# A change to a kernel

A Trainium2 kernel in Tile for eight cores. Each change is traced through the code before it is run; then its result is given, and at the end why.

## The inputs

From the reference program:

~~~python
D_MODEL = 1024
BATCH = 1
SEQ = 1024
DEPTH = 1
CHUNK = 64
D_POOL = D_MODEL // 2
POOL_WINDOWS = (2, 4, 8, 16)
POOL_GROUPS = len(POOL_WINDOWS)
POOL_GC = D_POOL // POOL_GROUPS
D_MLSTM = D_MODEL // 2
N_HEADS = 4
HEAD_DIM = D_MLSTM // N_HEADS
CONV_K = 4
N_GROUPS = 4
EXPERTS_PER_GROUP = 8
N_EXPERTS = N_GROUPS * EXPERTS_PER_GROUP
TOP_K = 2
D_EXPERT = D_MODEL // 2
MOE_BLOCK = 128
EPS = 1e-6
SPLIT_SIZES = (D_POOL, D_MLSTM, D_MLSTM, D_MLSTM, D_MLSTM, N_HEADS, N_HEADS, D_MODEL, D_MODEL)
N_IN = sum(SPLIT_SIZES)
kernel_name = "hybrid_pool_mlstm_hmoe_block"
_drawn_inputs = setup_float32
def setup_float32(seed: int = 0) -> dict:
    key = jax.random.key(0)
    ks = jax.random.split(key, 24)
    nrm = jax.random.normal
    f32 = jnp.float32
    x = nrm(ks[0], (BATCH, SEQ, D_MODEL), f32)
    g_mix = 1.0 + 0.1 * nrm(ks[1], (DEPTH, D_MODEL), f32)
    w_in = nrm(ks[2], (DEPTH, D_MODEL, N_IN), f32) * D_MODEL ** -0.5
    b_i = 0.1 * nrm(ks[3], (DEPTH, N_HEADS), f32)
    b_f = jnp.linspace(3.0, 6.0, N_HEADS, dtype=f32)[None] + 0.1 * nrm(ks[4], (DEPTH, N_HEADS), f32)
    b_if = jnp.concatenate([b_i, b_f], axis=-1)
    conv_q = nrm(ks[5], (DEPTH, CONV_K, D_MLSTM), f32) * CONV_K ** -0.5
    conv_k = nrm(ks[6], (DEPTH, CONV_K, D_MLSTM), f32) * CONV_K ** -0.5
    g_head = 1.0 + 0.1 * nrm(ks[7], (DEPTH, D_MLSTM), f32)
    w_pool = nrm(ks[8], (DEPTH, POOL_GROUPS, POOL_GC, POOL_GC), f32) * POOL_GC ** -0.5
    pool_scale = 1.0 + 0.1 * nrm(ks[9], (DEPTH, D_POOL), f32)
    w_br_a = nrm(ks[10], (DEPTH, D_POOL, D_MODEL), f32) * D_POOL ** -0.5
    w_br_b = nrm(ks[11], (DEPTH, D_MLSTM, D_MODEL), f32) * D_MLSTM ** -0.5
    w_out = nrm(ks[12], (DEPTH, D_MODEL, D_MODEL), f32) * D_MODEL ** -0.5
    g_ffn = 1.0 + 0.1 * nrm(ks[13], (DEPTH, D_MODEL), f32)
    w_rg = nrm(ks[14], (DEPTH, D_MODEL, N_GROUPS), f32) * D_MODEL ** -0.5
    b_rg = 0.01 * nrm(ks[15], (DEPTH, N_GROUPS), f32)
    w_re = nrm(ks[16], (DEPTH, D_MODEL, N_EXPERTS), f32) * D_MODEL ** -0.5
    b_re = 0.01 * nrm(ks[17], (DEPTH, N_EXPERTS), f32)
    w_e_gate = nrm(ks[18], (DEPTH, N_EXPERTS, D_MODEL, D_EXPERT), f32) * D_MODEL ** -0.5
    w_e_up = nrm(ks[19], (DEPTH, N_EXPERTS, D_MODEL, D_EXPERT), f32) * D_MODEL ** -0.5
    w_e_down = nrm(ks[20], (DEPTH, N_EXPERTS, D_EXPERT, D_MODEL), f32) * D_EXPERT ** -0.5
    g_final = 1.0 + 0.1 * nrm(ks[21], (D_MODEL,), f32)
    return {"x": x, "g_mix": g_mix, "w_in": w_in, "b_if": b_if, "conv_q": conv_q,
            "conv_k": conv_k, "g_head": g_head, "w_pool": w_pool, "pool_scale": pool_scale,
            "w_br_a": w_br_a, "w_br_b": w_br_b, "w_out": w_out, "g_ffn": g_ffn,
            "w_rg": w_rg, "b_rg": b_rg, "w_re": w_re, "b_re": b_re, "w_e_gate": w_e_gate,
            "w_e_up": w_e_up, "w_e_down": w_e_down, "g_final": g_final}
def setup_float32(seed=0):
    import zlib
    import numpy as np
    out = dict(_drawn_inputs(seed))
    spreads = {}
    factors = {'b_rg': 42.114, 'b_re': 6.237}
    for name, (base, spread) in spreads.items():
        noise = np.random.default_rng([zlib.crc32(name.encode()), seed]).standard_normal(out[name].shape)
        drawn = base * np.exp(spread * noise) if base else spread * noise
        out[name] = __import__('jax').numpy.asarray(drawn.astype(out[name].dtype))
    for name, factor in factors.items():
        out[name] = (out[name] * factor).astype(out[name].dtype)
    return out
def setup_inputs():
    return {k: jnp.asarray(v).astype(jnp.bfloat16) for k, v in setup_float32(0).items()}
~~~

## The kernel

This version passes the check below. Parts that the changes do not touch are left out, as marked.

~~~python
import numpy as np
import ml_dtypes
import concourse.bass as bass
import concourse.tile as tile
from concourse import mybir
from concourse.kernels.custom_comms import mesh
BF = mybir.dt.bfloat16
F32 = mybir.dt.float32
I32 = mybir.dt.int32
U32 = mybir.dt.uint32
ALU = mybir.AluOpType
ACTF = mybir.ActivationFunctionType
AX = mybir.AxisListType
GROUPS = [list(range(8))]
NEG = -1.0e30
EPS = 1e-6
KSC = 128 ** -0.5
WINS = (2, 4, 8, 16)
def input_shard_spec():
    return {}
def _tables():
    p = np.arange(128)
    ident = np.eye(128, dtype=np.float32)
    su = (p[:, None] < p[None, :]).astype(np.float32)
    ones = np.ones((128, 128), np.float32)
    iota1 = np.broadcast_to(p[None, :] + 1.0, (128, 128)).astype(np.float32)
    maskneg = np.where(p[:, None] <= p[None, :], 0.0, NEG).astype(np.float32)
    rd = np.zeros((128, 8, 4, 5), np.float32)
    rd[..., 0] = p[:, None, None]
    rd[..., 1] = np.arange(8)[None, :, None]
    rd[..., 2] = 1.0
    cb = np.concatenate([ident, su, ones, iota1, maskneg, rd.reshape(128, 160)], axis=1)
    band = np.zeros((8, 128, 4, 128), np.float32)
    bandh = np.zeros((8, 16, 4, 128), np.float32)
    for c in range(8):
# ... lines 36 to 59 left out
    return (cb.astype(bf), band.reshape(8, 128, 512).astype(bf),
            bandh.reshape(8, 16, 512).astype(bf), pc, cf)
_DBG = None
def kernel(tc, ins, outs):
    nc = tc.nc
    out = outs[0]
    V, S, T, GP, SY = nc.vector, nc.scalar, nc.tensor, nc.gpsimd, nc.sync
# ... lines 67 to 72 left out
    def dbg(name, ap):
        if _DBG is not None and name in _DBG:
            d = nc.dram_tensor("dbg_" + name, list(ap.shape), ap.dtype)
            SY.dma_start(out=d[tuple(slice(None) for _ in ap.shape)], in_=ap)
    Hd = nc.dram_tensor("h_all", [1024, 1024], BF)
    Hm = nc.dram_tensor("h_mine", [128, 1024], BF)
    Yd = nc.dram_tensor("y_part", [1024, 1024], BF)
    pid = SY.partition_id()
    pidm = SY.snap((pid + 7) % 8, min_val=0, max_val=7)
    with (
# ... lines 83 to 87 left out
    ):
        def bank(shape, dt=F32):
            return ps.tile(shape, dt, tag="b", name="bk")
        xt = act.tile([128, 1024], BF, name="xt")
        xh = wk.tile([16, 1024], BF, tag="s2", bufs=6, name="xh")
        SY.dma_start(out=xt[:], in_=ins["x"][0, bass.ds(pid * 128, 128), :])
        SY.dma_start(out=xh[:], in_=ins["x"][0, bass.ds(pidm * 128 + 112, 16), :])
        cb = cst.tile([128, 800], BF, name="cb")
        S.dma_start(out=cb[:], in_=t_cb[:, :])
        ident, su, ones = cb[:, 0:128], cb[:, 128:256], cb[:, 256:384]
        iota1, maskneg = cb[:, 384:512], cb[:, 512:640]
        rd = cb[:, 640:800].rearrange("p (t g c) -> p t g c", t=8, g=4)
        rows = cst.tile([44, 128], BF, name="rows")
        S.dma_start(out=rows[0:16, :], in_=ins["conv_q"][0].rearrange("j (h c) -> (j h) c", c=128))
        S.dma_start(out=rows[16:32, :], in_=ins["conv_k"][0].rearrange("j (h c) -> (j h) c", c=128))
        S.dma_start(out=rows[32:40, :], in_=ins["g_mix"][0].rearrange("(k c) -> k c", c=128))
        S.dma_start(out=rows[40:44, :], in_=ins["pool_scale"][0].rearrange("(k c) -> k c", c=128))
        cf = cst.tile([128, 672], F32, name="cf")
        S.dma_start(out=cf[:], in_=t_cf[:, :])
        identf = cf[:, 0:128]
        sel = cf[0:4, 128:640].rearrange("p (h m) -> p h m", h=4)
        scan01 = cf[:, 640:672]
        pc = cst.tile([128, 20], F32, name="pc")
        SY.dma_start(out=pc[:], in_=t_pc[bass.ds(pid, 1), :, :].rearrange("a p c -> (a p) c"))
        wif = cst.tile([128, 8, 8], BF, name="wif")
        win = ins["w_in"][0].rearrange("(k p) n -> p k n", p=128)
        SY.dma_start(out=wif[:], in_=win[:, :, 2560:2568])
        bif = cst.tile([4, 2], BF, name="bif")
        S.dma_start(out=bif[:], in_=ins["b_if"][0].rearrange("(a h) -> h a", a=2))
        def wtile(src, eng=SY, n=512, k=8):
            t = wp.tile([128, k, n], BF, tag="w8", name="w8")
            eng.dma_start(out=t[:], in_=src)
            return t
        diag = act.tile([128, 32, 128], BF, tag="gd", name="diag")
# ... lines 122 to 125 left out
        band = cst.tile([128, 4, 128], BF, name="band")
        SY.dma_start(out=band[:], in_=t_band[bass.ds(pid, 1), :, :].rearrange("a p (g t) -> (a p) g t", g=4))
        bandh = cst.tile([16, 4, 128], BF, name="bandh")
        SY.dma_start(out=bandh[:], in_=t_bandh[bass.ds(pid, 1), :, :].rearrange("a p (g t) -> (a p) g t", g=4))
        wpool = cst.tile([128, 4, 128], BF, name="wpool")
        SY.dma_start(out=wpool[:], in_=ins["w_pool"][0].rearrange("g c d -> c g d"))
        wo = wtile(win[:, :, 2048:2560])
        ghB = cst.tile([128, 512], BF, name="ghB")
        SY.dma_start(out=ghB[:], in_=ins["g_head"][0:1, :].broadcast_to([128, 512]))
# ... lines 135 to 139 left out
        gfB = cst.tile([128, 1024], BF, name="gfB")
        SY.dma_start(out=gfB[:], in_=ins["g_ffn"][0:1, :].broadcast_to([128, 1024]))
        V.tensor_scalar(out=gfB[:], in0=gfB[:], scalar1=32.0, scalar2=None, op0=ALU.mult)
        gnB = cst.tile([128, 1024], BF, name="gnB")
        SY.dma_start(out=gnB[:], in_=ins["g_final"][:].unsqueeze(0).broadcast_to([128, 1024]))
        V.tensor_scalar(out=gnB[:], in0=gnB[:], scalar1=32.0, scalar2=None, op0=ALU.mult)
        brB = cst.tile([128, 36], BF, name="brB")
        SY.dma_start(out=brB[:, 0:4], in_=ins["b_rg"][0:1, :].broadcast_to([128, 4]))
        SY.dma_start(out=brB[:, 4:36], in_=ins["b_re"][0:1, :].broadcast_to([128, 32]))
        wr = cst.tile([128, 8, 36], BF, name="wr")
        SY.dma_start(out=wr[:, :, 0:4], in_=ins["w_rg"][0].rearrange("(k p) n -> p k n", p=128))
        SY.dma_start(out=wr[:, :, 4:36], in_=ins["w_re"][0].rearrange("(k p) n -> p k n", p=128))
        zt = wk.tile([128, 1024], BF, tag="s2", bufs=6, name="zt")
        GP.memset(zt[:], 0.0)
        for i in range(8):
            SY.dma_start(out=Yd[i * 128:(i + 1) * 128, :], in_=zt[:])
        weg = ins["w_e_gate"][0].rearrange("(g c) (k p) f -> c g p k f", c=8, p=128)
        weu = ins["w_e_up"][0].rearrange("(g c) (k p) f -> c g p k f", c=8, p=128)
        wed = ins["w_e_down"][0].rearrange("(g c) (k p) f -> c g p k f", c=8, p=128)
        ewt = []
        def load_expert(g):
            a = wtile(weg[bass.ds(pid, 1), g].rearrange("c p k f -> (c p) k f"))
            b = wtile(weu[bass.ds(pid, 1), g].rearrange("c p k f -> (c p) k f"))
            c = wtile(wed[bass.ds(pid, 1), g].rearrange("c p k f -> (c p) k f"), n=1024, k=4)
            ewt.append((a, b, c))
        colT = bank([128, 44], BF)
        T.transpose(colT[:], rows[:], ident[0:44, 0:44])
        col = cst.tile([128, 44], F32, name="col")
        V.tensor_copy(out=col[:], in_=colT[:])
# ... lines 169 to 171 left out
        sq = wk.tile([128, 1024], BF, tag="s2", bufs=6, name="sq")
        ss = act.tile([128, 2], F32, name="ss")
        S.activation(out=sq[:], in_=xt[:], func=ACTF.Square, accum_out=ss[:, 0:1])
        sqh = wk.tile([16, 1024], BF, tag="s2", bufs=6, name="sqh")
        S.activation(out=sqh[:], in_=xh[:], func=ACTF.Square, accum_out=ss[0:16, 1:2])
        rst = act.tile([128, 2], F32, name="rst")
        mh = cst.tile([128, 4], F32, name="mh")
        V.memset(mh[:], -0.5)
        def rstd_of(o, i):
            n = i.shape[0]
            V.tensor_scalar(out=o, in0=i, scalar1=1024.0 * EPS, scalar2=None, op0=ALU.add)
            GP.tensor_tensor(out=o, in0=o, in1=mh[0:n, 0:1], op=ALU.pow)
        rstd_of(rst[:, 0:1], ss[:, 0:1])
        rstd_of(rst[0:16, 1:2], ss[0:16, 1:2])
        hb = wk.tile([128, 1024], BF, tag="s2", bufs=6, name="hb")
        V.tensor_scalar(out=hb[:], in0=xt[:], scalar1=rst[:, 0:1], scalar2=32.0, op0=ALU.mult, op1=ALU.mult)
        hh = wk.tile([16, 1024], BF, tag="s2", bufs=6, name="hh")
        V.tensor_scalar(out=hh[:], in0=xh[:], scalar1=rst[0:16, 1:2], scalar2=pc[0:16, 0:1], op0=ALU.mult, op1=ALU.mult)
        hT = act.tile([128, 8, 144], BF, name="hT")
# ... lines 191 to 207 left out
        biff = act.tile([4, 2], F32, name="biff")
        V.tensor_copy(out=biff[:], in_=bif[:])
        G4 = wk.tile([4, 8, 128], F32, tag="f1024", name="G4")
        ig, fg, nf, lf, bc, aa, AA, nA = [G4[:, i, :] for i in range(8)]
        wl = nf
        V.tensor_scalar(out=fg, in0=gp_[:, 1, :], scalar1=biff[:, 1:2], scalar2=None, op0=ALU.add)
        V.tensor_scalar(out=ig, in0=gp_[:, 0, :], scalar1=biff[:, 0:1], scalar2=None, op0=ALU.add)
        V.scalar_tensor_tensor(out=nf, in0=fg, scalar=-1.0, in1=fg, op0=ALU.mult, op1=ALU.min)
        S.activation(out=nf, in_=nf, func=ACTF.Exp)
        S.activation(out=nf, in_=nf, func=ACTF.Ln, bias=1.0)
        V.scalar_tensor_tensor(out=lf, in0=fg, scalar=0.0, in1=nf, op0=ALU.min, op1=ALU.subtract)
        one4 = act.tile([4, 128], F32, name="one4")
        V.memset(one4[:], 1.0)
        V.tensor_tensor_scan(out=bc, data0=one4[:], data1=lf, initial=0.0, op0=ALU.mult, op1=ALU.add)
        V.tensor_tensor(out=aa, in0=ig, in1=bc, op=ALU.subtract)
        V.tensor_tensor_scan(out=AA, data0=aa, data1=aa, initial=NEG, op0=ALU.max, op1=ALU.max)
        V.tensor_scalar(out=nA, in0=AA, scalar1=-1.0, scalar2=None, op0=ALU.mult)
        st4 = act.tile([4, 4], F32, name="st4")
        V.tensor_copy(out=st4[:, 0:1], in_=bc[:, 127:128])
        V.tensor_tensor(out=st4[:, 1:2], in0=bc[:, 127:128], in1=AA[:, 127:128], op=ALU.add)
        V.tensor_scalar(out=st4[:, 2:3], in0=nA[:, 127:128], scalar1=float(np.log(KSC)), scalar2=None, op0=ALU.add)
        S.activation(out=wl, in_=aa, func=ACTF.Exp, bias=st4[:, 2:3])
# ... lines 230 to 232 left out
        cols = act.tile([128, 16], F32, name="cols")
        V.tensor_copy(out=cols[:], in_=cps[:])
# ... lines 235 to 238 left out
        E = act.tile([128, 4, 128], F32, name="E")
        for h in range(4):
            V.scalar_tensor_tensor(out=E[:, h, :], in0=nAb[:, h, :], scalar=a_c[:, h:h + 1], in1=maskneg, op0=ALU.add, op1=ALU.add)
        S.activation(out=E[:].rearrange("p h t -> p (h t)"), in_=E[:].rearrange("p h t -> p (h t)"), func=ACTF.Exp)
        d8 = act.tile([4, 8], F32, name="d8")
        V.tensor_scalar(out=d8[:, 0:4], in0=identf[0:4, 0:4], scalar1=st4[:, 0:1], scalar2=None, op0=ALU.mult)
        V.tensor_scalar(out=d8[:, 4:8], in0=identf[0:4, 0:4], scalar1=st4[:, 1:2], scalar2=None, op0=ALU.mult)
# ... lines 246 to 248 left out
        payf = act.tile([128, 266], F32, name="payf")
        pay = payf[:, 0:258].bitcast(BF)
        V.tensor_copy(out=payf[:, 258:266], in_=sps[:])
        qkT = []
        for qi, w in enumerate((wq, wk_)):
            zz = act.tile([128, 4, 144], BF, name=f"zz{qi}")
# ... lines 255 to 268 left out
            th = wk.tile([128, 512], F32, tag="th", name="th")
            S.activation(out=th[:], in_=cp[:].rearrange("p h t -> p (h t)"), func=ACTF.Tanh)
            qt = act.tile([128, 4, 128], BF, name=f"qT{qi}")
# ... lines 272 to 277 left out
        vx = act.tile([128, 4, 129], BF, name="vx")
        V.memset(vx[:, :, 128:129], 1.0)
        S.copy(out=vx[:, :, 0:128], in_=vp[:].rearrange("p (h e) -> p h e", h=4))
# ... lines 281 to 283 left out
        kw = act.tile([128, 4, 128], BF, name="kw")
# ... lines 285 to 295 left out
        gathf = act.tile([128, 8, 266], F32, tag="gd", name="gath")
        mesh.tile_mesh_allgather_device(tc, gathf[:], payf[:], "R p f -> S p R f", replica_groups=GROUPS)
        for g in range(2):
            load_expert(g)
# ... lines 300 to 302 left out
        st = act.tile([128, 4, 128], BF, name="st")
        V.scalar_tensor_tensor(out=st[:].rearrange("p h t -> p (h t)"), in0=sp[:].rearrange("p h t -> p (h t)"), scalar=KSC, in1=E[:].rearrange("p h t -> p (h t)"), op0=ALU.mult, op1=ALU.mult)
        loc = act.tile([128, 4, 129], F32, name="loc")
# ... lines 306 to 320 left out
        ub = act.tile([128, 512], BF, name="ub")
        S.copy(out=ub[:], in_=up[:])
        uhb = act.tile([16, 512], BF, name="uhb")
        S.copy(out=uhb[:], in_=uhp[:])
# ... lines 325 to 328 left out
        dT = act.tile([128, 4, 128], BF, name="dT")
        V.tensor_copy(out=dT[:], in_=dp[:])
# ... lines 331 to 333 left out
        ypT = act.tile([128, 4, 128], BF, name="ypT")
# ... lines 335 to 339 left out
        og = act.tile([128, 512], F32, name="og")
        S.activation(out=og[:], in_=op[:], func=ACTF.Tanh, scale=0.5)
        V.scalar_tensor_tensor(out=og[:], in0=og[:], scalar=1.0, in1=ghB[:], op0=ALU.add, op1=ALU.mult)
        tg = act.tile([128, 2, 1024], BF, name="tg")
# ... lines 344 to 349 left out
        ma = wk.tile([128, 1024], F32, tag="f1024", name="ma")
# ... lines 351 to 357 left out
        blm = act.tile([128, 4, 8], F32, name="blm")
        Bj = act.tile([128, 4, 8], F32, name="Bj")
        amj = act.tile([128, 4, 8], F32, name="amj")
        jm = pc[:, 1:9].unsqueeze(1).broadcast_to([128, 4, 8])
        jn = pc[:, 9:17].unsqueeze(1).broadcast_to([128, 4, 8])
        V.tensor_tensor(out=blm[:], in0=stg[:, :, 0:4].rearrange("p j h -> p h j"), in1=jm, op=ALU.mult)
        V.tensor_tensor(out=amj[:], in0=stg[:, :, 4:8].rearrange("p j h -> p h j"), in1=jn, op=ALU.add)
        V.tensor_tensor_scan(out=Bj[:].rearrange("p h j -> p (h j)"), data0=scan01, data1=blm[:].rearrange("p h j -> p (h j)"), initial=0.0, op0=ALU.mult, op1=ALU.add)
        V.tensor_tensor(out=amj[:], in0=amj[:], in1=Bj[:], op=ALU.subtract)
        mx = act.tile([128, 8], F32, name="mx")
        V.tensor_reduce(out=mx[:, 0:4], in_=amj[:], axis=AX.X, op=ALU.max)
        V.tensor_scalar(out=mx[:, 0:4], in0=mx[:, 0:4], scalar1=0.0, scalar2=None, op0=ALU.max)
        mp = act.tile([128, 4], F32, name="mp")
        V.tensor_tensor(out=mp[:], in0=mx[:, 0:4], in1=Bj[:, :, 7], op=ALU.add)
        V.tensor_tensor(out=amj[:], in0=amj[:], in1=mx[:, 0:4].unsqueeze(2).broadcast_to([128, 4, 8]), op=ALU.subtract)
        sj = act.tile([128, 4, 8], F32, name="sj")
        S.activation(out=sj[:].rearrange("p h j -> p (h j)"), in_=amj[:].rearrange("p h j -> p (h j)"), func=ACTF.Exp)
        sm = act.tile([128, 8, 4], F32, name="sm")
# ... lines 376 to 381 left out
        num = act.tile([128, 4, 129], F32, name="num")
        mv = act.tile([128, 4, 2], F32, name="mv")
        for hp in range(2):
            ips = [bank([128, 129]) for _ in range(2)]
            for j in range(2):
                h = hp * 2 + j
                for c in range(7):
                    sc = wk.tile([128, 129], BF, tag="sc", bufs=8, name="sc")
# ... lines 390 to 395 left out
                ti = wk.tile([128, 129], F32, tag="ti", name="ti")
                S.activation(out=ti[:], in_=ips[j][:], func=ACTF.Copy, scale=wi[:, h:h + 1])
                V.scalar_tensor_tensor(out=num[:, h, :], in0=loc[:, h, :], scalar=rl[:, h:h + 1], in1=ti[:], op0=ALU.mult, op1=ALU.add)
                bs = wk.tile([128, 6], F32, tag="bs", name="bs")
# ... lines 400 to 407 left out
        hm = act.tile([128, 512], BF, name="hm")
        for h in range(4):
            hn = wk.tile([128, 128], F32, tag="hn", name="hn")
            V.tensor_scalar(out=hn[:], in0=num[:, h, 0:128], scalar1=mv[:, h, 0:1], scalar2=rs_[:, h:h + 1], op0=ALU.subtract, op1=ALU.mult)
            V.tensor_tensor(out=hm[:, h * 128:(h + 1) * 128], in0=hn[:], in1=og[:, h * 128:(h + 1) * 128], op=ALU.mult)
        dbg("hm", hm[:])
# ... lines 414 to 416 left out
        hmT = act.tile([128, 4, 128], BF, name="hmT")
        V.tensor_copy(out=hmT[:, 0:2, :], in_=hmp[:, 0:2, :])
        S.copy(out=hmT[:, 2:4, :], in_=hmp[:, 2:4, :])
        mg = wk.tile([128, 1024], BF, tag="s2", bufs=6, name="mg")
        mT = wk.tile([128, 8, 128], BF, tag="s2", bufs=6, name="mT")
        for i in range(2):
# ... lines 423 to 426 left out
            mb = wk.tile([128, 512], F32, tag="th", name="mb")
# ... lines 428 to 433 left out
        x1 = act.tile([128, 1024], F32, name="x1")
        ss2 = act.tile([128, 4], F32, name="ss2")
        for i in range(2):
# ... lines 437 to 441 left out
            sq2 = wk.tile([128, 512], F32, tag="th", name="sq2")
            S.activation(out=sq2[:], in_=x1[:, sl], func=ACTF.Square, accum_out=ss2[:, i:i + 1])
        dbg("x1", x1[:])
        for g in range(2, 4):
            load_expert(g)
        V.tensor_tensor(out=ss2[:, 2:3], in0=ss2[:, 0:1], in1=ss2[:, 1:2], op=ALU.add)
        rstd_of(ss2[:, 3:4], ss2[:, 2:3])
        h2 = wk.tile([128, 1024], F32, tag="f1024", name="h2")
        hhi = wk.tile([128, 1024], BF, tag="s2", bufs=6, name="hhi")
        hlo = wk.tile([128, 1024], BF, tag="s2", bufs=6, name="hlo")
        V.scalar_tensor_tensor(out=h2[:], in0=x1[:], scalar=ss2[:, 3:4], in1=gfB[:], op0=ALU.mult, op1=ALU.mult)
        S.copy(out=hhi[:], in_=h2[:])
        V.tensor_tensor(out=hlo[:], in0=h2[:], in1=hhi[:], op=ALU.subtract)
        S.dma_start(out=Hm[:, :], in_=hhi[:])
        mesh.tile_mesh_allgather_device(tc, Hd[:, :], Hm[:, :], replica_groups=GROUPS, stream="h")
        h2T = []
        for src in (hhi, hlo):
            pt = bank([128, 8, 128], BF)
            for k in range(8):
                T.transpose(pt[:, k, :], src[:, k * 128:(k + 1) * 128], ident)
            d = wk.tile([128, 8, 128], BF, tag="s2", bufs=6, name="h2T" + str(len(h2T)))
            V.tensor_copy(out=d[:, 0:4, :], in_=pt[:, 0:4, :])
            S.copy(out=d[:, 4:8, :], in_=pt[:, 4:8, :])
            h2T.append(d)
        lg = bank([128, 36])
        for i in range(16):
            T.matmul(lg[:], lhsT=h2T[i // 8][:, i % 8, :], rhs=wr[:, i % 8, :], start=(i == 0), stop=(i == 15))
        L = act.tile([128, 36], F32, name="L")
        V.tensor_tensor(out=L[:], in0=lg[:], in1=brB[:], op=ALU.add)
        dbg("L", L[:])
        r_ = act.tile([128, 16], F32, name="r_")
        gmax, ngmax, Z, v1n, s2, zs, gw = [r_[:, i:i + 1] for i in range(7)]
        V.tensor_reduce(out=gmax, in_=L[:, 0:4], axis=AX.X, op=ALU.max)
        V.tensor_scalar(out=ngmax, in0=gmax, scalar1=-1.0, scalar2=None, op0=ALU.mult)
        ge = act.tile([128, 4], F32, name="ge")
        S.activation(out=ge[:], in_=L[:, 0:4], func=ACTF.Exp, bias=ngmax, accum_out=Z)
        gm = act.tile([128, 4], F32, name="gm")
        V.tensor_scalar(out=gm[:], in0=L[:, 0:4], scalar1=gmax, scalar2=NEG, op0=ALU.is_lt, op1=ALU.mult)
        el = act.tile([128, 4, 8], F32, name="el")
        V.tensor_tensor(out=el[:], in0=L[:, 4:36].rearrange("p (g e) -> p g e", g=4), in1=gm[:].unsqueeze(2).broadcast_to([128, 4, 8]), op=ALU.add)
        m8 = act.tile([128, 8], F32, name="m8")
# ... lines 483 to 485 left out
        ee = act.tile([128, 32], F32, name="ee")
        S.activation(out=ee[:], in_=elf, func=ACTF.Exp, bias=v1n)
        me = act.tile([128, 32], F32, name="me")
        V.scalar_tensor_tensor(out=me[:], in0=elf, scalar=m8[:, 1:2], in1=ee[:], op0=ALU.is_ge, op1=ALU.mult, accum_out=s2)
        V.tensor_tensor(out=zs, in0=Z, in1=s2, op=ALU.mult)
        V.reciprocal(out=gw, in_=zs)
        Gs = act.tile([128, 8, 4], F32, name="Gs")
        V.tensor_scalar(out=Gs[:].rearrange("p c g -> p g c"), in0=me[:].rearrange("p (g c) -> p g c", g=4), scalar1=gw, scalar2=None, op0=ALU.mult)
        GA = act.tile([128, 8, 4], F32, name="GA")
        mesh.tile_mesh_alltoall_device(tc, GA[:], Gs[:], "R p S f -> S p R f", replica_groups=GROUPS, stream="g")
        dbg("GA", GA[:])
        Mk = act.tile([128, 32], BF, name="Mk")
        GAf = GA[:].rearrange("p t g -> p (t g)")
        V.tensor_scalar(out=Mk[:], in0=GAf, scalar1=0.0, scalar2=None, op0=ALU.is_gt)
        V.tensor_copy(out=rd[:, :, :, 3], in_=GA[:])
        V.tensor_tensor(out=rd[:, :, :, 4], in0=GA[:], in1=rd[:, :, :, 3], op=ALU.subtract)
        pp = bank([128, 32])
        T.matmul(pp[:], lhsT=su, rhs=Mk[:], start=True, stop=False)
        for d in range(1, 8):
            T.matmul(pp[:, d * 4:32], lhsT=ones, rhs=Mk[:, 0:32 - 4 * d], start=False, stop=(d == 7))
        key = act.tile([128, 32], F32, name="key")
        V.scalar_tensor_tensor(out=key[:], in0=pp[:], scalar=1.0, in1=Mk[:], op0=ALU.add, op1=ALU.mult)
        idxg = act.tile([128, 4], U32, name="idxg")
        idxs = act.tile([128, 4], U32, name="idxs")
        gs = act.tile([128, 4], F32, name="gs")
        xgs = []
        for g in range(4):
            si = bank([128, 5])
            for t in range(8):
                oh = wk.tile([128, 128], BF, tag="oh", bufs=8, name="oh")
                V.tensor_scalar(out=oh[:], in0=iota1, scalar1=key[:, t * 4 + g:t * 4 + g + 1], scalar2=None, op0=ALU.is_equal)
                T.matmul(si[:], lhsT=oh[:], rhs=rd[:, t, g, :], start=(t == 0), stop=(t == 7))
            sic = wk.tile([128, 5], F32, tag="sic", bufs=4, name="sic")
            V.tensor_copy(out=sic[:], in_=si[:])
            ixf = wk.tile([128, 1], F32, tag="ixf", bufs=4, name="ixf")
            V.scalar_tensor_tensor(out=ixf[:], in0=sic[:, 1:2], scalar=128.0, in1=sic[:, 0:1], op0=ALU.mult, op1=ALU.add)
            V.tensor_copy(out=idxg[:, g:g + 1], in_=ixf[:])
            iv = wk.tile([128, 1], F32, tag="iv", bufs=4, name="iv")
            V.tensor_scalar(out=iv[:], in0=sic[:, 2:3], scalar1=-4096.0, scalar2=4096.0, op0=ALU.mult, op1=ALU.add)
            V.tensor_tensor(out=idxs[:, g:g + 1], in0=iv[:], in1=ixf[:], op=ALU.add)
            V.tensor_scalar(out=gs[:, g:g + 1], in0=sic[:, 3:4], scalar1=sic[:, 4:5], scalar2=0.5, op0=ALU.add, op1=ALU.mult)
            xg = wk.tile([128, 1024], BF, tag="xg", bufs=4, name="xg")
            GP.indirect_dma_start(out=xg[:], out_offset=None, in_=Hd[:, :],
                                  in_offset=bass.IndirectOffsetOnAxis(ap=idxg[:, g:g + 1], axis=0))
            xgs.append(xg)
        for g in range(4):
            xg = xgs[g]
            wg_, wu_, wd_ = ewt[g]
# ... lines 534 to 536 left out
            xgT = wk.tile([128, 8, 128], BF, tag="xgT", name="xgT")
            V.tensor_copy(out=xgT[:, 0:4, :], in_=pt[:, 0:4, :])
            S.copy(out=xgT[:, 4:8, :], in_=pt[:, 4:8, :])
            gps, ups = bank([128, 512]), bank([128, 512])
            for k in range(8):
                T.matmul(gps[:], lhsT=xgT[:, k, :], rhs=wg_[:, k, :], start=(k == 0), stop=(k == 7))
            for k in range(8):
                T.matmul(ups[:], lhsT=xgT[:, k, :], rhs=wu_[:, k, :], start=(k == 0), stop=(k == 7))
            th = wk.tile([128, 512], F32, tag="th", name="th2")
            S.activation(out=th[:], in_=gps[:], func=ACTF.Tanh, scale=0.5)
            V.scalar_tensor_tensor(out=th[:], in0=th[:], scalar=1.0, in1=gps[:], op0=ALU.add, op1=ALU.mult)
            hd = wk.tile([128, 512], BF, tag="hd", name="hd")
            V.tensor_tensor(out=hd[:], in0=th[:], in1=ups[:], op=ALU.mult)
            hp_ = bank([128, 4, 128], BF)
            for k in range(4):
                T.transpose(hp_[:, k, :], hd[:, k * 128:(k + 1) * 128], ident)
            hdT = wk.tile([128, 4, 128], BF, tag="hdT", name="hdT")
            V.tensor_copy(out=hdT[:, 0:2, :], in_=hp_[:, 0:2, :])
            S.copy(out=hdT[:, 2:4, :], in_=hp_[:, 2:4, :])
            ys = wk.tile([128, 1024], BF, tag="ys", name="ys")
            for i in range(2):
                yps = bank([128, 512])
                for k in range(4):
                    T.matmul(yps[:], lhsT=hdT[:, k, :], rhs=wd_[:, k, i * 512:(i + 1) * 512], start=(k == 0), stop=(k == 3))
                if i == 0:
                    V.tensor_scalar(out=ys[:, 0:512], in0=yps[:], scalar1=gs[:, g:g + 1], scalar2=None, op0=ALU.mult)
                else:
                    S.activation(out=ys[:, 512:1024], in_=yps[:], func=ACTF.Copy, scale=gs[:, g:g + 1])
            GP.indirect_dma_start(out=Yd[:, :], out_offset=bass.IndirectOffsetOnAxis(ap=idxs[:, g:g + 1], axis=0),
                                  in_=ys[:], in_offset=None, bounds_check=1023, oob_is_err=False)
        yrs = []
        for i in range(2):
            yr = wp.tile([128, 8, 512], BF, tag="w8", name="yr")
            mesh.tile_mesh_alltoall_device(tc, yr[:], Yd[:, i * 512:(i + 1) * 512], "R (S p) f -> S p R f", sizes={"S": 8}, replica_groups=GROUPS, stream=f"y{i}")
            yrs.append(yr)
        x2 = wk.tile([128, 1024], F32, tag="f1024", name="x2")
        ss3 = act.tile([128, 4], F32, name="ss3")
        for i in range(2):
# ... lines 575 to 579 left out
            sq3 = wk.tile([128, 512], F32, tag="th", name="sq3")
# ... lines 581 to 583 left out
        ob = wk.tile([128, 1024], BF, tag="s2", bufs=6, name="ob")
        V.scalar_tensor_tensor(out=ob[:], in0=x2[:], scalar=ss3[:, 3:4], in1=gnB[:], op0=ALU.mult, op1=ALU.mult)
        for i in range(2):
            sl = slice(i * 512, (i + 1) * 512)
            oa = wp.tile([128, 8, 512], BF, tag="w8", name="oa")
# ... lines 589 to 591 left out
~~~

## The check

Each version is built for the chip and then run in the instruction-level simulator with its race detector on. The run must end, and the outputs must be finite and agree with the reference within bounds. A version can fail by a data race, a semaphore race, a deadlock, NaN or inf, wrong values, a read of memory that it has not written, or a refusal by the build. The simulator fills memory that was never written with NaN and refuses most reads of bytes that still belong to an earlier tile. Tile gives a tile its slot at its first write; tiles of one tag take their slots in the order in which the code first writes them, while other ready work may be reordered; a deadlock over slots is found when the kernel is built. The race detector takes semaphore waits and drains, with what follows from them, as order. Queue order serves between TensorE's matmuls and transposes, except in the row-tile case below; on another engine it does not order a compute instruction's write after an earlier compute instruction's read, whatever the distance. It also counts as data races, when nothing orders them, two engines on one PSUM bank and 32-partition quadrant, reads included; two matmuls from different row tiles of one tiling mode into one bank and quadrant; and two Pool instructions in which different Q7 cores both read or both write the same 16 partitions, the cores being counted from each operand's start partition. A wait on an engine's compute instruction covers its earlier compute instructions. Most reads of SBUF or PSUM bytes last written under another tensor's name are refused, padding included.

## Change 1, to the kernel above

~~~diff
--- before.py
+++ after.py
@@ -25,11 +25,10 @@
     ones = np.ones((128, 128), np.float32)
     iota1 = np.broadcast_to(p[None, :] + 1.0, (128, 128)).astype(np.float32)
     maskneg = np.where(p[:, None] <= p[None, :], 0.0, NEG).astype(np.float32)
-    rd = np.zeros((128, 8, 4, 5), np.float32)
+    rd = np.zeros((128, 8, 4, 4), np.float32)
     rd[..., 0] = p[:, None, None]
-    rd[..., 1] = np.arange(8)[None, :, None]
-    rd[..., 2] = 1.0
-    cb = np.concatenate([ident, su, ones, iota1, maskneg, rd.reshape(128, 160)], axis=1)
+    rd[..., 1] = np.arange(8)[None, :, None] - 32.0
+    cb = np.concatenate([ident, su, ones, iota1, maskneg, rd.reshape(128, 128)], axis=1)
     band = np.zeros((8, 128, 4, 128), np.float32)
     bandh = np.zeros((8, 16, 4, 128), np.float32)
     for c in range(8):
@@ -59,7 +58,6 @@
     bf = ml_dtypes.bfloat16
     return (cb.astype(bf), band.reshape(8, 128, 512).astype(bf),
             bandh.reshape(8, 16, 512).astype(bf), pc, cf)
-_DBG = None
 def kernel(tc, ins, outs):
     nc = tc.nc
     out = outs[0]
@@ -70,13 +68,9 @@
     t_bandh = nc.inline_tensor(bandh_np, name="t_bandh")
     t_pc = nc.inline_tensor(pc_np, name="t_pc")
     t_cf = nc.inline_tensor(cf_np, name="t_cf")
-    def dbg(name, ap):
-        if _DBG is not None and name in _DBG:
-            d = nc.dram_tensor("dbg_" + name, list(ap.shape), ap.dtype)
-            SY.dma_start(out=d[tuple(slice(None) for _ in ap.shape)], in_=ap)
     Hd = nc.dram_tensor("h_all", [1024, 1024], BF)
-    Hm = nc.dram_tensor("h_mine", [128, 1024], BF)
-    Yd = nc.dram_tensor("y_part", [1024, 1024], BF)
+    Yd = [nc.dram_tensor(f"y_part{i}", [1024, 512], BF) for i in range(2)]
+    SYNC = mybir.DependencyInfo(mybir.DependencyClass.Sync, mybir.DependencyReason.DATA)
     pid = SY.partition_id()
     pidm = SY.snap((pid + 7) % 8, min_val=0, max_val=7)
     with (
@@ -92,11 +86,11 @@
         xh = wk.tile([16, 1024], BF, tag="s2", bufs=6, name="xh")
         SY.dma_start(out=xt[:], in_=ins["x"][0, bass.ds(pid * 128, 128), :])
         SY.dma_start(out=xh[:], in_=ins["x"][0, bass.ds(pidm * 128 + 112, 16), :])
-        cb = cst.tile([128, 800], BF, name="cb")
+        cb = cst.tile([128, 768], BF, name="cb")
         S.dma_start(out=cb[:], in_=t_cb[:, :])
         ident, su, ones = cb[:, 0:128], cb[:, 128:256], cb[:, 256:384]
         iota1, maskneg = cb[:, 384:512], cb[:, 512:640]
-        rd = cb[:, 640:800].rearrange("p (t g c) -> p t g c", t=8, g=4)
+        rd = cb[:, 640:768].rearrange("p (t g c) -> p t g c", t=8, g=4)
         rows = cst.tile([44, 128], BF, name="rows")
         S.dma_start(out=rows[0:16, :], in_=ins["conv_q"][0].rearrange("j (h c) -> (j h) c", c=128))
         S.dma_start(out=rows[16:32, :], in_=ins["conv_k"][0].rearrange("j (h c) -> (j h) c", c=128))
@@ -116,8 +110,12 @@
         S.dma_start(out=bif[:], in_=ins["b_if"][0].rearrange("(a h) -> h a", a=2))
         def wtile(src, eng=SY, n=512, k=8):
             t = wp.tile([128, k, n], BF, tag="w8", name="w8")
-            eng.dma_start(out=t[:], in_=src)
+            d = eng.dma_start(out=t[:], in_=src)
+            wloads.append(d)
+            if len(wloads) > 2:
+                tc.add_manual_dep(d.ins, wloads[-3].ins.name, SYNC, reason="at most two weight loads in flight")
             return t
+        wloads = []
         diag = act.tile([128, 32, 128], BF, tag="gd", name="diag")
         wq = wtile(win[:, :, 512:1024])
         wk_ = wtile(win[:, :, 1024:1536])
@@ -146,22 +144,24 @@
         brB = cst.tile([128, 36], BF, name="brB")
         SY.dma_start(out=brB[:, 0:4], in_=ins["b_rg"][0:1, :].broadcast_to([128, 4]))
         SY.dma_start(out=brB[:, 4:36], in_=ins["b_re"][0:1, :].broadcast_to([128, 32]))
-        wr = cst.tile([128, 8, 36], BF, name="wr")
-        SY.dma_start(out=wr[:, :, 0:4], in_=ins["w_rg"][0].rearrange("(k p) n -> p k n", p=128))
-        SY.dma_start(out=wr[:, :, 4:36], in_=ins["w_re"][0].rearrange("(k p) n -> p k n", p=128))
+        wrb = cst.tile([128, 8, 36], BF, name="wrb")
+        SY.dma_start(out=wrb[:, :, 0:4], in_=ins["w_rg"][0].rearrange("(k p) n -> p k n", p=128))
+        SY.dma_start(out=wrb[:, :, 4:36], in_=ins["w_re"][0].rearrange("(k p) n -> p k n", p=128))
+        wr = cst.tile([128, 8, 36], F32, name="wr")
+        GP.tensor_copy(out=wr[:], in_=wrb[:])
         zt = wk.tile([128, 1024], BF, tag="s2", bufs=6, name="zt")
         GP.memset(zt[:], 0.0)
         for i in range(8):
-            SY.dma_start(out=Yd[i * 128:(i + 1) * 128, :], in_=zt[:])
+            SY.dma_start(out=Yd[i // 4][(i % 4) * 256:(i % 4 + 1) * 256, :].rearrange("(p a) f -> p (a f)", a=2), in_=zt[:])
         weg = ins["w_e_gate"][0].rearrange("(g c) (k p) f -> c g p k f", c=8, p=128)
         weu = ins["w_e_up"][0].rearrange("(g c) (k p) f -> c g p k f", c=8, p=128)
         wed = ins["w_e_down"][0].rearrange("(g c) (k p) f -> c g p k f", c=8, p=128)
-        ewt = []
-        def load_expert(g):
-            a = wtile(weg[bass.ds(pid, 1), g].rearrange("c p k f -> (c p) k f"))
-            b = wtile(weu[bass.ds(pid, 1), g].rearrange("c p k f -> (c p) k f"))
-            c = wtile(wed[bass.ds(pid, 1), g].rearrange("c p k f -> (c p) k f"), n=1024, k=4)
-            ewt.append((a, b, c))
+        ewt = [[None] * 3 for _ in range(4)]
+        def load_gu(g):
+            ewt[g][0] = wtile(weg[bass.ds(pid, 1), g].rearrange("c p k f -> (c p) k f"))
+            ewt[g][1] = wtile(weu[bass.ds(pid, 1), g].rearrange("c p k f -> (c p) k f"))
+        def load_down(g):
+            ewt[g][2] = wtile(wed[bass.ds(pid, 1), g].rearrange("c p k f -> (c p) k f"), n=1024, k=4)
         colT = bank([128, 44], BF)
         T.transpose(colT[:], rows[:], ident[0:44, 0:44])
         col = cst.tile([128, 44], F32, name="col")
@@ -295,8 +295,8 @@
                 S.copy(out=pay[:, 258:516], in_=cl[:].rearrange("p h e -> p (h e)"))
         gathf = act.tile([128, 8, 266], F32, tag="gd", name="gath")
         mesh.tile_mesh_allgather_device(tc, gathf[:], payf[:], "R p f -> S p R f", replica_groups=GROUPS)
-        for g in range(2):
-            load_expert(g)
+        for g in range(3):
+            load_gu(g)
         sp = bank([128, 4, 128])
         for h in range(4):
             T.matmul(sp[:, h, :], lhsT=kT[:, h, :], rhs=qT[:, h, :], start=True, stop=True)
@@ -410,7 +410,6 @@
             hn = wk.tile([128, 128], F32, tag="hn", name="hn")
             V.tensor_scalar(out=hn[:], in0=num[:, h, 0:128], scalar1=mv[:, h, 0:1], scalar2=rs_[:, h:h + 1], op0=ALU.subtract, op1=ALU.mult)
             V.tensor_tensor(out=hm[:, h * 128:(h + 1) * 128], in0=hn[:], in1=og[:, h * 128:(h + 1) * 128], op=ALU.mult)
-        dbg("hm", hm[:])
         hmp = bank([128, 4, 128], BF)
         for h in range(4):
             T.transpose(hmp[:, h, :], hm[:, h * 128:(h + 1) * 128], ident)
@@ -433,6 +432,8 @@
             S.copy(out=mT[:, i * 4:(i + 1) * 4, :], in_=mp_[:])
         x1 = act.tile([128, 1024], F32, name="x1")
         ss2 = act.tile([128, 4], F32, name="ss2")
+        xg1 = wk.tile([128, 1024], F32, tag="f1024", name="xg1")
+        h2T = act.tile([128, 8, 128], F32, tag="gd", name="h2T")
         for i in range(2):
             xo = bank([128, 512])
             for k in range(8):
@@ -441,42 +442,34 @@
             V.scalar_tensor_tensor(out=x1[:, sl], in0=xo[:], scalar=0.5, in1=xt[:, sl], op0=ALU.mult, op1=ALU.add)
             sq2 = wk.tile([128, 512], F32, tag="th", name="sq2")
             S.activation(out=sq2[:], in_=x1[:, sl], func=ACTF.Square, accum_out=ss2[:, i:i + 1])
-        dbg("x1", x1[:])
-        for g in range(2, 4):
-            load_expert(g)
+            V.tensor_tensor(out=xg1[:, sl], in0=x1[:, sl], in1=gfB[:, sl], op=ALU.mult)
+            pt = bank([128, 4, 128])
+            for k in range(4):
+                kk = i * 4 + k
+                T.transpose(pt[:, k, :], xg1[:, kk * 128:(kk + 1) * 128], identf)
+            S.copy(out=h2T[:, i * 4:(i + 1) * 4, :], in_=pt[:])
+        load_gu(3)
+        for g in range(4):
+            load_down(g)
         V.tensor_tensor(out=ss2[:, 2:3], in0=ss2[:, 0:1], in1=ss2[:, 1:2], op=ALU.add)
         rstd_of(ss2[:, 3:4], ss2[:, 2:3])
-        h2 = wk.tile([128, 1024], F32, tag="f1024", name="h2")
         hhi = wk.tile([128, 1024], BF, tag="s2", bufs=6, name="hhi")
-        hlo = wk.tile([128, 1024], BF, tag="s2", bufs=6, name="hlo")
-        V.scalar_tensor_tensor(out=h2[:], in0=x1[:], scalar=ss2[:, 3:4], in1=gfB[:], op0=ALU.mult, op1=ALU.mult)
-        S.copy(out=hhi[:], in_=h2[:])
-        V.tensor_tensor(out=hlo[:], in0=h2[:], in1=hhi[:], op=ALU.subtract)
-        S.dma_start(out=Hm[:, :], in_=hhi[:])
-        mesh.tile_mesh_allgather_device(tc, Hd[:, :], Hm[:, :], replica_groups=GROUPS, stream="h")
-        h2T = []
-        for src in (hhi, hlo):
-            pt = bank([128, 8, 128], BF)
-            for k in range(8):
-                T.transpose(pt[:, k, :], src[:, k * 128:(k + 1) * 128], ident)
-            d = wk.tile([128, 8, 128], BF, tag="s2", bufs=6, name="h2T" + str(len(h2T)))
-            V.tensor_copy(out=d[:, 0:4, :], in_=pt[:, 0:4, :])
-            S.copy(out=d[:, 4:8, :], in_=pt[:, 4:8, :])
-            h2T.append(d)
+        S.activation(out=hhi[:, 0:512], in_=xg1[:, 0:512], func=ACTF.Copy, scale=ss2[:, 3:4])
+        V.tensor_scalar(out=hhi[:, 512:1024], in0=xg1[:, 512:1024], scalar1=ss2[:, 3:4], scalar2=None, op0=ALU.mult)
+        mesh.tile_mesh_allgather_device(tc, Hd[:, :], hhi[:], "R p f -> S (R p) f", replica_groups=GROUPS, stream="h")
         lg = bank([128, 36])
-        for i in range(16):
-            T.matmul(lg[:], lhsT=h2T[i // 8][:, i % 8, :], rhs=wr[:, i % 8, :], start=(i == 0), stop=(i == 15))
+        for k in range(8):
+            T.matmul(lg[:], lhsT=h2T[:, k, :], rhs=wr[:, k, :], start=(k == 0), stop=(k == 7))
         L = act.tile([128, 36], F32, name="L")
-        V.tensor_tensor(out=L[:], in0=lg[:], in1=brB[:], op=ALU.add)
-        dbg("L", L[:])
+        V.scalar_tensor_tensor(out=L[:], in0=lg[:], scalar=ss2[:, 3:4], in1=brB[:], op0=ALU.mult, op1=ALU.add)
         r_ = act.tile([128, 16], F32, name="r_")
         gmax, ngmax, Z, v1n, s2, zs, gw = [r_[:, i:i + 1] for i in range(7)]
         V.tensor_reduce(out=gmax, in_=L[:, 0:4], axis=AX.X, op=ALU.max)
+        gm = act.tile([128, 4], F32, name="gm")
+        V.tensor_scalar(out=gm[:], in0=L[:, 0:4], scalar1=gmax, scalar2=NEG, op0=ALU.is_lt, op1=ALU.mult)
         V.tensor_scalar(out=ngmax, in0=gmax, scalar1=-1.0, scalar2=None, op0=ALU.mult)
         ge = act.tile([128, 4], F32, name="ge")
         S.activation(out=ge[:], in_=L[:, 0:4], func=ACTF.Exp, bias=ngmax, accum_out=Z)
-        gm = act.tile([128, 4], F32, name="gm")
-        V.tensor_scalar(out=gm[:], in0=L[:, 0:4], scalar1=gmax, scalar2=NEG, op0=ALU.is_lt, op1=ALU.mult)
         el = act.tile([128, 4, 8], F32, name="el")
         V.tensor_tensor(out=el[:], in0=L[:, 4:36].rearrange("p (g e) -> p g e", g=4), in1=gm[:].unsqueeze(2).broadcast_to([128, 4, 8]), op=ALU.add)
         m8 = act.tile([128, 8], F32, name="m8")
@@ -487,87 +480,103 @@
         S.activation(out=ee[:], in_=elf, func=ACTF.Exp, bias=v1n)
         me = act.tile([128, 32], F32, name="me")
         V.scalar_tensor_tensor(out=me[:], in0=elf, scalar=m8[:, 1:2], in1=ee[:], op0=ALU.is_ge, op1=ALU.mult, accum_out=s2)
-        V.tensor_tensor(out=zs, in0=Z, in1=s2, op=ALU.mult)
+        V.tensor_scalar(out=zs, in0=s2, scalar1=Z, scalar2=2.0, op0=ALU.mult, op1=ALU.mult)
         V.reciprocal(out=gw, in_=zs)
         Gs = act.tile([128, 8, 4], F32, name="Gs")
         V.tensor_scalar(out=Gs[:].rearrange("p c g -> p g c"), in0=me[:].rearrange("p (g c) -> p g c", g=4), scalar1=gw, scalar2=None, op0=ALU.mult)
         GA = act.tile([128, 8, 4], F32, name="GA")
         mesh.tile_mesh_alltoall_device(tc, GA[:], Gs[:], "R p S f -> S p R f", replica_groups=GROUPS, stream="g")
-        dbg("GA", GA[:])
         Mk = act.tile([128, 32], BF, name="Mk")
         GAf = GA[:].rearrange("p t g -> p (t g)")
         V.tensor_scalar(out=Mk[:], in0=GAf, scalar1=0.0, scalar2=None, op0=ALU.is_gt)
-        V.tensor_copy(out=rd[:, :, :, 3], in_=GA[:])
-        V.tensor_tensor(out=rd[:, :, :, 4], in0=GA[:], in1=rd[:, :, :, 3], op=ALU.subtract)
-        pp = bank([128, 32])
-        T.matmul(pp[:], lhsT=su, rhs=Mk[:], start=True, stop=False)
+        pp = bank([128, 36])
+        T.matmul(pp[:, 0:32], lhsT=su, rhs=Mk[:], start=True, stop=False)
         for d in range(1, 8):
             T.matmul(pp[:, d * 4:32], lhsT=ones, rhs=Mk[:, 0:32 - 4 * d], start=False, stop=(d == 7))
+        for d in range(8):
+            T.matmul(pp[:, 32:36], lhsT=ones, rhs=Mk[:, d * 4:d * 4 + 4], start=(d == 0), stop=(d == 7))
         key = act.tile([128, 32], F32, name="key")
-        V.scalar_tensor_tensor(out=key[:], in0=pp[:], scalar=1.0, in1=Mk[:], op0=ALU.add, op1=ALU.mult)
+        V.scalar_tensor_tensor(out=key[:], in0=pp[:, 0:32], scalar=1.0, in1=Mk[:], op0=ALU.add, op1=ALU.mult)
+        GP.tensor_copy(out=rd[:, :, :, 2], in_=GA[:])
+        GP.tensor_tensor(out=rd[:, :, :, 3], in0=GA[:], in1=rd[:, :, :, 2], op=ALU.subtract)
+        cnt = act.tile([128, 4], I32, name="cnt")
+        V.tensor_scalar(out=cnt[:], in0=pp[:, 32:36], scalar1=1.0, scalar2=128.0, op0=ALU.max, op1=ALU.min)
         idxg = act.tile([128, 4], U32, name="idxg")
         idxs = act.tile([128, 4], U32, name="idxs")
         gs = act.tile([128, 4], F32, name="gs")
         xgs = []
+        for b in range(2):
+            si = bank([128, 2, 4])
+            for j in range(2):
+                g = b * 2 + j
+                for t in range(8):
+                    oh = wk.tile([128, 128], BF, tag="oh", bufs=8, name="oh")
+                    V.tensor_scalar(out=oh[:], in0=iota1, scalar1=key[:, t * 4 + g:t * 4 + g + 1], scalar2=None, op0=ALU.is_equal)
+                    T.matmul(si[:, j, :], lhsT=oh[:], rhs=rd[:, t, g, :], start=(t == 0), stop=(t == 7))
+            sic = wk.tile([128, 2, 4], F32, tag="sic", name="sic")
+            V.tensor_copy(out=sic[:], in_=si[:])
+            bs2 = slice(b * 2, b * 2 + 2)
+            ixf = wk.tile([128, 2], F32, tag="ixf", name="ixf")
+            V.scalar_tensor_tensor(out=ixf[:], in0=sic[:, :, 1], scalar=128.0, in1=sic[:, :, 0], op0=ALU.mult, op1=ALU.add)
+            V.tensor_scalar(out=idxg[:, bs2], in0=ixf[:], scalar1=4096.0, scalar2=1023.0, op0=ALU.add, op1=ALU.min)
+            V.tensor_scalar(out=idxs[:, bs2], in0=ixf[:], scalar1=4096.0, scalar2=None, op0=ALU.add)
+            V.tensor_tensor(out=gs[:, bs2], in0=sic[:, :, 2], in1=sic[:, :, 3], op=ALU.add)
+            for j in range(2):
+                g = b * 2 + j
+                xg = wk.tile([128, 1024], BF, tag="xg", bufs=4, name="xg")
+                GP.indirect_dma_start(out=xg[:], out_offset=None, in_=Hd[:, :],
+                                      in_offset=bass.IndirectOffsetOnAxis(ap=idxg[:, g:g + 1], axis=0))
+                xgs.append(xg)
+        nregs = []
         for g in range(4):
-            si = bank([128, 5])
-            for t in range(8):
-                oh = wk.tile([128, 128], BF, tag="oh", bufs=8, name="oh")
-                V.tensor_scalar(out=oh[:], in0=iota1, scalar1=key[:, t * 4 + g:t * 4 + g + 1], scalar2=None, op0=ALU.is_equal)
-                T.matmul(si[:], lhsT=oh[:], rhs=rd[:, t, g, :], start=(t == 0), stop=(t == 7))
-            sic = wk.tile([128, 5], F32, tag="sic", bufs=4, name="sic")
-            V.tensor_copy(out=sic[:], in_=si[:])
-            ixf = wk.tile([128, 1], F32, tag="ixf", bufs=4, name="ixf")
-            V.scalar_tensor_tensor(out=ixf[:], in0=sic[:, 1:2], scalar=128.0, in1=sic[:, 0:1], op0=ALU.mult, op1=ALU.add)
-            V.tensor_copy(out=idxg[:, g:g + 1], in_=ixf[:])
-            iv = wk.tile([128, 1], F32, tag="iv", bufs=4, name="iv")
-            V.tensor_scalar(out=iv[:], in0=sic[:, 2:3], scalar1=-4096.0, scalar2=4096.0, op0=ALU.mult, op1=ALU.add)
-            V.tensor_tensor(out=idxs[:, g:g + 1], in0=iv[:], in1=ixf[:], op=ALU.add)
-            V.tensor_scalar(out=gs[:, g:g + 1], in0=sic[:, 3:4], scalar1=sic[:, 4:5], scalar2=0.5, op0=ALU.add, op1=ALU.mult)
-            xg = wk.tile([128, 1024], BF, tag="xg", bufs=4, name="xg")
-            GP.indirect_dma_start(out=xg[:], out_offset=None, in_=Hd[:, :],
-                                  in_offset=bass.IndirectOffsetOnAxis(ap=idxg[:, g:g + 1], axis=0))
-            xgs.append(xg)
+            n = T.value_load(cnt[0:1, g:g + 1], min_val=1, max_val=128)
+            sr = T.shape_register(g)
+            T.move_shape([sr], [[(1, n)]])
+            nregs.append(sr)
+        hds = []
         for g in range(4):
-            xg = xgs[g]
-            wg_, wu_, wd_ = ewt[g]
+            xg, sr = xgs[g], nregs[g]
+            wg_, wu_, _ = ewt[g]
             pt = bank([128, 8, 128], BF)
             for k in range(8):
                 T.transpose(pt[:, k, :], xg[:, k * 128:(k + 1) * 128], ident)
             xgT = wk.tile([128, 8, 128], BF, tag="xgT", name="xgT")
             V.tensor_copy(out=xgT[:, 0:4, :], in_=pt[:, 0:4, :])
             S.copy(out=xgT[:, 4:8, :], in_=pt[:, 4:8, :])
-            gps, ups = bank([128, 512]), bank([128, 512])
-            for k in range(8):
-                T.matmul(gps[:], lhsT=xgT[:, k, :], rhs=wg_[:, k, :], start=(k == 0), stop=(k == 7))
-            for k in range(8):
-                T.matmul(ups[:], lhsT=xgT[:, k, :], rhs=wu_[:, k, :], start=(k == 0), stop=(k == 7))
+            gu = []
+            for w in (wg_, wu_):
+                o = bank([128, 4, 128])
+                for f in range(4):
+                    for k in range(8):
+                        T.matmul(o[:, f, :].shape_from_register(sr), lhsT=w[:, k, f * 128:(f + 1) * 128],
+                                 rhs=xgT[:, k, :].shape_from_register(sr), start=(k == 0), stop=(k == 7))
+                gu.append(o[:].rearrange("p f t -> p (f t)"))
             th = wk.tile([128, 512], F32, tag="th", name="th2")
-            S.activation(out=th[:], in_=gps[:], func=ACTF.Tanh, scale=0.5)
-            V.scalar_tensor_tensor(out=th[:], in0=th[:], scalar=1.0, in1=gps[:], op0=ALU.add, op1=ALU.mult)
-            hd = wk.tile([128, 512], BF, tag="hd", name="hd")
-            V.tensor_tensor(out=hd[:], in0=th[:], in1=ups[:], op=ALU.mult)
-            hp_ = bank([128, 4, 128], BF)
-            for k in range(4):
-                T.transpose(hp_[:, k, :], hd[:, k * 128:(k + 1) * 128], ident)
-            hdT = wk.tile([128, 4, 128], BF, tag="hdT", name="hdT")
-            V.tensor_copy(out=hdT[:, 0:2, :], in_=hp_[:, 0:2, :])
-            S.copy(out=hdT[:, 2:4, :], in_=hp_[:, 2:4, :])
-            ys = wk.tile([128, 1024], BF, tag="ys", name="ys")
-            for i in range(2):
+            S.activation(out=th[:], in_=gu[0], func=ACTF.Tanh, scale=0.5)
+            V.scalar_tensor_tensor(out=th[:], in0=th[:], scalar=1.0, in1=gu[0], op0=ALU.add, op1=ALU.mult)
+            hd = wk.tile([128, 4, 128], BF, tag="hd", bufs=4, name="hd")
+            V.tensor_tensor(out=hd[:].rearrange("p f t -> p (f t)"), in0=th[:], in1=gu[1], op=ALU.mult)
+            hds.append(hd)
+        yrs = []
+        for i in range(2):
+            prev = []
+            for g in range(4):
+                wd_ = ewt[g][2]
                 yps = bank([128, 512])
                 for k in range(4):
-                    T.matmul(yps[:], lhsT=hdT[:, k, :], rhs=wd_[:, k, i * 512:(i + 1) * 512], start=(k == 0), stop=(k == 3))
-                if i == 0:
-                    V.tensor_scalar(out=ys[:, 0:512], in0=yps[:], scalar1=gs[:, g:g + 1], scalar2=None, op0=ALU.mult)
+                    T.matmul(yps[:], lhsT=hds[g][:, k, :], rhs=wd_[:, k, i * 512:(i + 1) * 512], start=(k == 0), stop=(k == 3))
+                ys = wk.tile([128, 512], BF, tag="ys", bufs=4, name="ys")
+                if g % 2 == 0:
+                    V.tensor_scalar(out=ys[:], in0=yps[:], scalar1=gs[:, g:g + 1], scalar2=None, op0=ALU.mult)
                 else:
-                    S.activation(out=ys[:, 512:1024], in_=yps[:], func=ACTF.Copy, scale=gs[:, g:g + 1])
-            GP.indirect_dma_start(out=Yd[:, :], out_offset=bass.IndirectOffsetOnAxis(ap=idxs[:, g:g + 1], axis=0),
-                                  in_=ys[:], in_offset=None, bounds_check=1023, oob_is_err=False)
-        yrs = []
-        for i in range(2):
+                    S.activation(out=ys[:], in_=yps[:], func=ACTF.Copy, scale=gs[:, g:g + 1])
+                d = GP.indirect_dma_start(out=Yd[i][:, :], out_offset=bass.IndirectOffsetOnAxis(ap=idxs[:, g:g + 1], axis=0),
+                                          in_=ys[:], in_offset=None, bounds_check=1023, oob_is_err=False)
+                for q in prev:
+                    tc.declare_no_dep(d.ins, q.ins, reason="disjoint rows")
+                prev.append(d)
             yr = wp.tile([128, 8, 512], BF, tag="w8", name="yr")
-            mesh.tile_mesh_alltoall_device(tc, yr[:], Yd[:, i * 512:(i + 1) * 512], "R (S p) f -> S p R f", sizes={"S": 8}, replica_groups=GROUPS, stream=f"y{i}")
+            mesh.tile_mesh_alltoall_device(tc, yr[:], Yd[i][:, :], "R (S p) f -> S p R f", sizes={"S": 8}, replica_groups=GROUPS, stream=f"y{i}")
             yrs.append(yr)
         x2 = wk.tile([128, 1024], F32, tag="f1024", name="x2")
         ss3 = act.tile([128, 4], F32, name="ss3")
@@ -582,9 +591,9 @@
         V.tensor_tensor(out=ss3[:, 2:3], in0=ss3[:, 0:1], in1=ss3[:, 1:2], op=ALU.add)
         rstd_of(ss3[:, 3:4], ss3[:, 2:3])
         ob = wk.tile([128, 1024], BF, tag="s2", bufs=6, name="ob")
-        V.scalar_tensor_tensor(out=ob[:], in0=x2[:], scalar=ss3[:, 3:4], in1=gnB[:], op0=ALU.mult, op1=ALU.mult)
         for i in range(2):
             sl = slice(i * 512, (i + 1) * 512)
+            V.scalar_tensor_tensor(out=ob[:, sl], in0=x2[:, sl], scalar=ss3[:, 3:4], in1=gnB[:, sl], op0=ALU.mult, op1=ALU.mult)
             oa = wp.tile([128, 8, 512], BF, tag="w8", name="oa")
             mesh.tile_mesh_allgather_device(tc, oa[:], ob[:, sl], "R p f -> S p R f", replica_groups=GROUPS, stream=f"o{i}")
             SY.dma_start(out=out[0, :, sl].rearrange("(r p) f -> p r f", r=8), in_=oa[:])
~~~

### Trace

1. Diff inventory.
- `_tables`: `rd` loses its ones column; column 1 becomes t − 32; `cb` is 768 wide.
- `dbg` and `Hm` go; `Yd` becomes two [1024, 512] tensors.
- `wtile`: manual dependency on the load two earlier.
- `wr`: fp32, copied by Pool from `wrb`.
- Zero fill and the expert load order (tag w8) change.
- x1 loop: `xg1` (f1024), fp32 `h2T` (gd), a new bank per half.
- `hhi`, the h gather, router matmul and `L`: rstd applied late.
- Gate: the factor 0.5 moves into `zs`.
- `pp` gains columns 32:36; `cnt`, and Pool writes of `rd`.
- Index building in pairs; indices offset by 4096.
- Shape registers; gate and up matmuls transposed with a runtime column count.
- `hds` (4 slots), `ys` (4 slots), scatters with `declare_no_dep`.
- Output scaling by halves.

2. Tables. 640 + 8·4·4 = 768, which matches the slice. Does t − 32 decode? For t=0, p=5: 128·(−32)+5 = −4091, and adding 4096 gives 5. For t=7, p=127: −3200+127+4096 = 1023. An empty slot sums to 0 and becomes 4096: `idxg` clamps it to 1023, and `idxs` leaves it above `bounds_check=1023`. Values −32..−25 and 0..127 are exact in bf16. The arithmetic closes this. The part of `_tables` left out concerns `band` and others, so it does not bear here.

3. Weight loads. Can the throttle form a cycle? Load n depends on `wloads[-3]`, which is load n−2 after the append; the edge always points back in program order. `wloads = []` runs before the first call. For slots, the first expert batch is six tiles, as before (two experts times three), then six more. In the new order gate/up tiles 0..2 are used first and freed without any `load_down`. `yr` follows all twelve. The pool size is left out, but no early use waits on a late load in this order.

4. Zero fill. i=0 covers rows 0..255 of `Yd[0]`, i=3 rows 768..1023, i=4 rows 0..255 of `Yd[1]`, i=7 its last 256. Each maps to [128, 1024], which equals `zt`. All rows are written before a scatter that may skip some.

5. Router. `xg1` = x1·gfB; its fp32 transposes use fp32 `identf`, and the output `pt` is 4·128·4 = 2048 bytes, one bank. `h2T` is 4096 bytes in the gd tag, under gath's 8512, and its writes come after `gath` has been consumed. `L = lg·rstd + brB` equals the old expression, with one PSUM tensor input. Both halves of `h2T` are written before the eight matmuls. `wr` is written whole by Pool from `wrb`, whose columns 0:4 and 4:36 are both loaded. Pool touches SBUF only.

6. Group counts. Does `start=True` on `pp[:, 32:36]` damage columns 0:32? By the Trainium skill's PSUM page, first_mm clears bits over the bank, not data; the 0:32 group has finished by then, so its sums stay. The same applies to `si` with j=0 then j=1, and to `o` with f=0..3 taken one after another. `cnt` is each expert's token count, clamped to 1..128.

7. Pool writes of `rd`. The copy writes column 2 and the subtract reads it, each core on its own partitions, with Tile adding the wait. Column 3 is GA − bf16(GA), as before. `gs` adds the two; the 0.5 is now in `zs = s2·Z·2`, so gw is halved once. This closes.

8. Gate/up matmuls. `o = bank([128, 4, 128])`; each matmul writes `o[:, f, :].shape_from_register(sr)`, with `sr` holding `(1, n)`. With n=64, f=0 writes columns 0..63, f=1 128..191, f=2 256..319, f=3 384..447. What writes columns 64..127, 192..255, 320..383 and 448..511? No memset and no other matmul on `o` appears. `gu.append(o[:].rearrange(...))` takes all 512 columns, and `S.activation(out=th[:], in_=gu[0], ...)` reads all 512. The VectorE product and the `hd` multiply read the full range too.

9. Can n be 128 for every expert, which would fill the bank? The router keeps one group and two experts per token: 1024 tokens give 2048 assignments, over 32 experts a mean of 64. If all 32 had 128 there would be 4096. So at least one core has n < 128 for some g, and more than half of that range is typically unwritten.

10. What do those columns hold? The banks rotate under tag `b`; a slot earlier held transposes, `si`, `lg` or other tiles, so the bytes belong to an earlier tile, or were never written and are NaN. The first_mm flag changes bits, not data, by the skill's PSUM page, so it does not supply values. On the machine the junk stays in token columns n..127 of `hd`, hence rows n..127 of `yps` and `ys`, whose `idxs` is 4096 and is skipped: numerically harmless if finite. The check is stricter: it refuses most reads of bytes last written under another tensor's name. Does the refusal see the runtime shape? The register bounds the actual write, and for these matmuls likely only the bytes actually written are credited; if the simulator credited the static 128 columns instead, the read would be let through. The printed lines do not settle that, but the plain reading is a refused read at the Tanh.

11. Down projection. `hds[g][:, k, :]` is [f, token], already the lhsT layout, so dropping the `hp_` transposes is right. Four `hd` slots hold four experts across both i passes.

12. Scatters. Could two scatters on one core hit a row? A token's two experts lie in one group, so with one core index c per expert in a group, each core holds at most one of them. Rows across g are disjoint, so `declare_no_dep` is true as data. Whether the exchange of `Yd[i]` still waits on all four scatters rests on Tile's tracking, which the removal covers only pairwise among scatters; this stays a small doubt, met later than step 10.

13. Output. `ob` is written by halves, each before its gather; same bytes.

14. Weighing. Routing, gate scaling, accumulation groups and slots hold. The certain mismatch is step 8: writes of n columns against reads of 128 for each f, with n < 128 somewhere by step 9. It comes before the scatters. The forecast is a refused read of another tile's bytes in the gate/up bank, the alternative being NaN from never-written PSUM, or a pass if the simulator credits the static shape.

Verdict before the run: it reads memory that it has not written, or goes out of bounds (chance of passing: 24 in 100).

### Result

The version read memory that it had not written, or went out of bounds.

~~~text
concourse.bass_interp.WorkerFailure: Worker process crashed during simulation: 1 (exit code 1), 2 (exit code 1), 3 (exit code 1), 4 (exit code 1), 5 (exit code 1), 6 (exit code 1), 7 (exit code 1), 8 (exit code 1)
Worker 1 raised RuntimeError: Attempt to read data for psum tensor bk_1135 (id: 50) accessed memory that's potentially conflicting with
- bk_830 (line 84, id: 42)
(The other workers' errors are in this exception's `raised`, and on stderr.)
~~~

## Trying a fix

Steps 8 to 10 found it: bk_1135 (id 50) must be a gate/up bank `o`, whose unwritten tail columns still belong to bk_830 (id 42, line 84, the slot's earlier tile). The repair must give all 512 columns defined bytes under the new name.

~~~diff
--- before.py
+++ after.py
@@ -547,4 +547,5 @@
             for w in (wg_, wu_):
                 o = bank([128, 4, 128])
+                V.memset(o[:], 0.0)
                 for f in range(4):
                     for k in range(8):
~~~

The memset writes the whole bank first, and Tile orders the matmuls after it. `start=True` clears bits, not data, so tail columns stay zero and `hd` gets zeros there. One bank per projection is taken as before, in the same order. What remains is what the early stop hid: the scatters under `declare_no_dep`, which the race detector may judge by whole tensors, and the collectives that read `Yd[i]`. Chance of passing: 77 in 100.

The patched version passed the check.

The pass bears out that the unwritten tails of `o` were the fault: "must be a gate/up bank" was an inference, since the message names no instruction. The patch cures it, leaving `hd` tails zero, though the patched version was not run on a chip. It keeps the runtime column count in every gate and up matmul. It adds eight VectorE memsets, for each of which a bank's first matmul now waits. The try's "must give all 512 columns defined bytes" is stricter than the rule: the columns need defined bytes only because the printed readers, through the down projection, take them at full width.

## Why change 1 failed

The rule that decides is the check's: most reads of bytes last written under another tensor's name are refused. Before the change each gate and up matmul wrote `gps[:]` or `ups[:]` at its full 512 columns, so every full-width reader met bytes of its own tile.

On a chip the tail would reach only rows n and up of `ys`, whose index is 4096 and which `bounds_check=1023` drops; each output row depends on its own `hds` column alone. By the code, only the checker objects (not run).

The trace in hindsight. The forecast was right. Step 8 decided it, with step 10 naming the refusal. The result settles step 10's doubt: the runtime shape, not the static 128 columns, is credited.

Step 9 is unproved in one phrase: "more than half of that range is typically unwritten" does not follow from its own mean of 64, which leaves 64 of 128, half.

Step 9's "at least one core has n < 128" holds: 2048 assignments cannot fill 32 × 128 = 4096. The lines behind step 12's doubt about the exchange stand unchanged in the patched version, which passed. Step 3 rested on a pool size left out.

To carry over. When a matmul's column count becomes a runtime register, check that every later full-width read of that PSUM tile finds each column written under its own name, for instance by a memset of the whole tile before the first matmul.
